# A change to a kernel

A Trainium2 kernel in Tile. Each change is traced through the code before it is run; then its result is given, and at the end why.

## The inputs

From the reference program:

~~~python
D_MODEL = 1024
BATCH = 1
SEQ = 1024
DEPTH = 1
N_MEM = 256
D_MIX = D_MODEL
ML_HEADS = 4
ML_DH = D_MIX // 2 // ML_HEADS
ML_W = ML_HEADS * ML_DH
ML_CHUNK = 64
CONV_W = 4
FX_HEADS = 8
FX_DH = (D_MIX - ML_W) // FX_HEADS
FX_W = FX_HEADS * FX_DH
Q_BLOCK = 128
X_HEADS = 4
X_DH = D_MODEL // X_HEADS
D_FF = 4 * D_MODEL
EPS = 1e-6
IN_SIZES = (2 * ML_W, ML_W, ML_W, ML_HEADS, ML_HEADS, FX_W, FX_W, FX_W, FX_HEADS)
IN_COLS = 4 * ML_W + 2 * ML_HEADS + 3 * FX_W + FX_HEADS
kernel_name = "hymba_mlstm_fox_hybrid"
_drawn_inputs = setup_inputs
def setup_inputs(seed: int = 0) -> dict:
    key = jax.random.key(seed)
    ks = jax.random.split(key, 24)
    f32 = jnp.float32
    def w(k, shape, fan_in):
        return jax.random.normal(k, shape, f32) * (fan_in ** -0.5)
    def gain(k, shape):
        return 1.0 + 0.1 * jax.random.normal(k, shape, f32)
    def small(k, shape):
        return 0.01 * jax.random.normal(k, shape, f32)
    return {
        "x": jax.random.normal(ks[0], (BATCH, SEQ, D_MODEL), f32),
        "mem": jax.random.normal(ks[1], (BATCH, N_MEM, D_MODEL), f32),
        "ln1": gain(ks[2], (DEPTH, D_MODEL)),
        "w_in": w(ks[3], (DEPTH, D_MODEL, IN_COLS), D_MODEL),
        "ml_conv_w": w(ks[4], (DEPTH, CONV_W, 2 * ML_W), CONV_W),
        "ml_conv_b": small(ks[5], (DEPTH, 2 * ML_W)),
        "ml_b_i": small(ks[6], (DEPTH, ML_HEADS)),
        "ml_b_f": 3.0 + 0.1 * jax.random.normal(ks[7], (DEPTH, ML_HEADS), f32),
        "ml_norm": gain(ks[8], (DEPTH, ML_W)),
        "fx_b_f": 3.0 + 0.1 * jax.random.normal(ks[9], (DEPTH, FX_HEADS), f32),
        "w_out": w(ks[10], (DEPTH, D_MIX, D_MODEL), D_MIX),
        "ln_x": gain(ks[11], (DEPTH, D_MODEL)),
        "ln_mem": gain(ks[12], (DEPTH, D_MODEL)),
        "w_xq": w(ks[13], (DEPTH, D_MODEL, D_MODEL), D_MODEL),
        "w_xkv": w(ks[14], (DEPTH, D_MODEL, 2 * D_MODEL), D_MODEL),
        "w_xo": w(ks[15], (DEPTH, D_MODEL, D_MODEL), D_MODEL),
        "ln2": gain(ks[16], (DEPTH, D_MODEL)),
        "w_ff1": w(ks[17], (DEPTH, D_MODEL, D_FF), D_MODEL),
        "w_ff2": w(ks[18], (DEPTH, D_FF, D_MODEL), D_FF),
        "ln_f": gain(ks[19], (D_MODEL,)),
    }
def setup_inputs(seed=0):
    import zlib
    import numpy as np
    out = dict(_drawn_inputs(seed))
    spreads = {}
    factors = {'ml_conv_b': 8.0,
     'ml_b_i': 64.0,
     'ml_b_f': 30.192,
     'fx_b_f': 31.696,
     'ln_x': 5.23,
     'ln_mem': 3.704}
    for name, (base, spread) in spreads.items():
        noise = np.random.default_rng([zlib.crc32(name.encode()), seed]).standard_normal(out[name].shape)
        drawn = base * np.exp(spread * noise) if base else spread * noise
        out[name] = __import__('jax').numpy.asarray(drawn.astype(out[name].dtype))
    for name, factor in factors.items():
        out[name] = (out[name] * factor).astype(out[name].dtype)
    return out
~~~

## The kernel

This version passes the check below. Parts that the changes do not touch are left out, as marked.

~~~python
from contextlib import ExitStack
import numpy as np
import concourse.bass as bass
import concourse.tile as tile
from concourse import mybir
from concourse._compat import with_exitstack
F32 = mybir.dt.float32
F32R = mybir.dt.float32r
AF = mybir.ActivationFunctionType
ALU = mybir.AluOpType
PSUM = bass.MemoryType.PSUM
DRAM = bass.MemoryType.DRAM
P = 128
T = 1024
TH = 512
D = 1024
KT = D // P
NM = 256
MLH = 4
FXH = 8
FXD = 64
XH = 4
# ... lines 23 to 25 left out
def log1p_poly(degree=11):
# ... lines 27 to 29 left out
    c = np.polynomial.chebyshev.Chebyshev.fit(x, np.log1p(x) / x, degree - 1, domain=[0, 1])
    return [float(v) for v in c.convert(kind=np.polynomial.Polynomial).coef[::-1]]
@with_exitstack
def hybrid_layer(ctx: ExitStack, tc: tile.TileContext, a: dict, out: bass.AP):
    nc = tc.nc
    v, s, g = nc.vector, nc.scalar, nc.gpsimd
    pool = ctx.enter_context(tc.tile_pool(name="sb", bufs=1))
    psum = ctx.enter_context(tc.tile_pool(name="ps", bufs=1, space=PSUM))
    dram = ctx.enter_context(tc.tile_pool(name="dr", bufs=1, space=DRAM))
    count = [0]
    def name(tag):
        count[0] += 1
        return f"{tag}_{count[0]}"
    def sb(tag, shape, bufs, dt=F32):
# ... lines 44 to 50 stand in the diff
    def z4():
# ... lines 52 to 74 stand in the diff
    causal = const("causal", [P, P], BF16)
    g.memset(causal, 0.0)
    g.affine_select(out=causal, in_=causal, pattern=[[-1, P]], compare_op=ALU.is_ge, fill=-BIG, base=0, channel_multiplier=1)
    half = const("half", [P, 8])
    g.memset(half, -0.5)
    vec = const("vec", [P, a["vec"].shape[1]])
    def split(hi, lo, src, scale=None):
        if scale is None:
            s.activation(hi, src, AF.Copy)
            v.tensor_tensor(out=lo, in0=src, in1=hi.bitcast(F32), op=ALU.subtract)
        else:
            s.activation(hi, src, AF.Copy, scale=scale)
            v.scalar_tensor_tensor(out=lo, in0=src, scalar=scale, in1=hi.bitcast(F32), op0=ALU.mult, op1=ALU.subtract)
    def weights(src):
        raw = sb("wr", [P, 1024], 2)
        load(raw, src)
        hi = sb("wh", [P, 1024], 3, F32R)
        lo = sb("wl", [P, 1024], 3, F32R)
        split(hi, lo, raw)
        return hi, lo
    def mm3(ps, w, x, first, last):
        nc.tensor.matmul(ps, w[1], x[0], start=first, stop=False)
        nc.tensor.matmul(ps, w[0], x[1], start=False, stop=False)
        nc.tensor.matmul(ps, w[0], x[0], start=False, stop=last)
    def both(pair, f):
        return f(pair[0]), f(pair[1])
    def rsqrt_cols(out_, sums, scale, n):
        var = col("var", n)
        v.tensor_scalar(out=var, in0=sums, scalar1=scale, scalar2=EPS, op0=ALU.mult, op1=ALU.add)
        y = col("y", n)
        g.tensor_tensor(out=y, in0=var, in1=half[:, :n], op=ALU.pow)
        t = col("t", n)
        v.tensor_tensor(out=t, in0=y, in1=y, op=ALU.mult)
        v.tensor_tensor(out=t, in0=t, in1=var, op=ALU.mult)
        v.tensor_scalar(out=t, in0=t, scalar1=-0.5, scalar2=1.5, op0=ALU.mult, op1=ALU.add)
        v.tensor_tensor(out=out_, in0=y, in1=t, op=ALU.mult)
    def spread(ps, cols, n):
        for t in range(n):
# ... lines 113 to 144 stand in the diff
    VEC = {}
    at = 0
    for n_, w_ in (("ln1", 8), ("ln_x", 8), ("ln_mem", 8), ("ln2", 8), ("ln_f", 8), ("conv_w", 32), ("conv_b", 8), ("ml_norm", 4), ("b_i", 1), ("b_f", 1)):
        VEC[n_] = at
        at += w_
# ... lines 150 to 170 stand in the diff
            w = both(weights(a["w_xv"][c, i]), lambda t: t.rearrange("p (k c) -> p k c", k=2))
            for t in range(2):
                for k in range(2 * i, 2 * i + 2):
                    x = (hm[:, 0, k, t * P : (t + 1) * P], hm[:, 1, k, t * P : (t + 1) * P])
                    mm3(pss[t], x, both(w, lambda z: z[:, k % 2]), k == 0, k == KT - 1)
# ... lines 176 to 201 stand in the diff
        n_ = src.stop - src.start
        split(wg[:, :, dst : dst + n_], wg[:, :, dst + 32 : dst + 32 + n_], wg_raw[:, :, src])
    lf = w4((GW, T))
    ii = w4((GW, T))
    for hf in range(2):
        ps = mm()
        for k in range(KT):
            for p_ in (1, 0):
# ... lines 210 to 218 stand in the diff
    poly = log1p_poly()
    q = w4((GW, T))
    v.tensor_scalar(out=q, in0=e, scalar1=poly[0], scalar2=poly[1], op0=ALU.mult, op1=ALU.add)
    v.tensor_tensor(out=q, in0=q, in1=e, op=ALU.mult)
    for c in poly[2:]:
        v.scalar_tensor_tensor(out=q, in0=q, scalar=c, in1=e, op0=ALU.add, op1=ALU.mult)
    v.scalar_tensor_tensor(out=lf, in0=lf, scalar=0.0, in1=q, op0=ALU.min, op1=ALU.subtract)
    on = w4((GW, T))
    g.memset(on, 1.0)
    cum = e
    v.tensor_tensor_scan(out=cum, data0=on, data1=lf, initial=0.0, op0=ALU.mult, op1=ALU.add)
# ... lines 230 to 232 left out
    v.tensor_tensor_scan(out=run[0:MLH], data0=rel[0:MLH], data1=rel[0:MLH], initial=0.0, op0=ALU.max, op1=ALU.max)
    top = lf
    v.tensor_tensor(out=top[0:MLH], in0=cum[0:MLH], in1=run[0:MLH], op=ALU.add)
    neg = on
    v.tensor_scalar(out=neg[0:MLH], in0=run[0:MLH], scalar1=-1.0, scalar2=None, op0=ALU.mult)
    rows = dram.tile([MLH, T], F32, name="rows")
    load(rows, neg[0:MLH])
# ... lines 240 to 246 stand in the diff
    decay = dram.tile([2, 2, GW, T], F32, name="decay")
    cut = (w4(dt=F32R)[:GW], w4(dt=F32R)[:GW])
    for sign in range(2):
        split(cut[0], cut[1], cum, 1.0 - 2.0 * sign)
        for p_ in range(2):
            load(decay[sign, p_], cut[p_].bitcast(F32))
    def token_major(w_src, sink):
        for c in range(2):
            ws = [both(weights(w_src[c, i]), lambda t: t.rearrange("p (k c) -> p k c", k=4)) for i in range(2)]
            for t in range(8):
                hf, tt = divmod(t, 4)
                ps = mm()[:, 0:256]
                for k in range(KT):
                    x = both(h[hf], lambda z: z[:, k, tt * P : (tt + 1) * P])
                    mm3(ps, x, both(ws[k // 4], lambda z: z[:, k % 4]), k == 0, k == KT - 1)
                sink(t, c, ps)
    def conv_silu(n, hi, lo):
        w = weights(a["w_in"][n])
# ... lines 265 to 271 stand in the diff
        for j in range(1, 4):
            v.scalar_tensor_tensor(out=y, in0=z[:, j : j + T], scalar=vec[:, cw + j : cw + j + 1], in1=y, op0=ALU.mult, op1=ALU.add)
        t = z[:, 0:T]
        s.activation(t, y, AF.Tanh, scale=0.5)
        v.scalar_tensor_tensor(out=y, in0=t, scalar=1.0, in1=y, op0=ALU.add, op1=ALU.mult)
        split(hi, lo, y, 0.5)
# ... lines 278 to 284 stand in the diff
        dens = col("dens", 8)
        sqs = col("sqs", 8)
        for hf in range(2):
            nmb = w2("a")
            load(nmb, rows[hd : hd + 1, hf * TH : hf * TH + TH].broadcast_to([P, TH]))
            num = ov_()
            acc = w2("b")
            last = 4 * hf + 3
# ... lines 293 to 299 stand in the diff
                s.activation(wt[:, c0:], nmb[:, c0:], AF.Exp, bias=gcol[:, j, hd : hd + 1])
                if j >= 4 * hf:
                    n_ = d0 * P + P - c0
                    g.affine_select(out=wt[:, c0 : c0 + n_], in_=wt[:, c0 : c0 + n_], pattern=[[1, n_]], compare_op=ALU.is_ge, fill=0.0, base=c0 - d0 * P, channel_multiplier=-1)
                v.scalar_tensor_tensor(out=wt[:, c0:], in0=sp[:, c0:], scalar=float(P) ** -0.5, in1=wt[:, c0:], op0=ALU.mult, op1=ALU.mult)
                wh, wl = w2("d", dt=F32R), w2("e", dt=F32R)
                split(wh[:, c0:], wl[:, c0:], wt[:, c0:])
                if j:
                    g.tensor_tensor(out=acc[:, c0:], in0=wt[:, c0:], in1=acc[:, c0:], op=ALU.add)
# ... lines 309 to 315 stand in the diff
            sum_cols(ps[:, 4:8], sq, 4)
            s.activation(dens[:, 4 * hf : 4 * hf + 4], ps[:, 0:4], AF.Abs)
            v.tensor_copy(sqs[:, 4 * hf : 4 * hf + 4], ps[:, 4:8])
            nums.append(nsb)
        v.tensor_tensor(out=dens, in0=dens, in1=emc[:, :, hd], op=ALU.max)
        rd = col("rd", 8)
        v.reciprocal(rd, dens)
        v.tensor_tensor(out=sqs, in0=sqs, in1=rd, op=ALU.mult)
        v.tensor_tensor(out=sqs, in0=sqs, in1=rd, op=ALU.mult)
# ... lines 325 to 331 stand in the diff
            v.scalar_tensor_tensor(out=y, in0=og[:, hf * TH : hf * TH + TH], scalar=1.0, in1=y, op0=ALU.add, op1=ALU.mult)
            yh, yl = w2("y", dt=F32R), y.bitcast(F32R)
            split(yh, yl, y, 0.5)
            load(mix[hf, 0, :, hd], yh.bitcast(F32))
            load(mix[hf, 1, :, hd], yl.bitcast(F32))
    fqk = dram.tile([2, 2, 4, P, T], F32, name="fqk")
# ... lines 338 to 351 stand in the diff
        k = (w4(dt=F32R), w4(dt=F32R))
        conv_silu(hd, *q)
# ... lines 354 to 362 stand in the diff
        if hd < MLH - 1:
            ready = ml_project(hd + 1)
        else:
            token_major(a["w_fv"], fv_sink)
        fx_project(0, hd)
        fx_project(1, hd)
    fv = []
    for t in range(8):
        o = w4(dt=F32R)
        load(o.bitcast(F32), fvd[t].rearrange("p a b -> p (a b)"))
        fv.append(o.rearrange("p (h c) -> p h c", h=FXH))
    stacks = []
    for _ in range(2):
        t = act().rearrange("p a b -> p (a b)").rearrange("p (i c) -> p i c", i=4)
        g.memset(t[0:FXD, 2:4].bitcast(F32), 0.0)
        g.memset(t[32:34, 2].bitcast(F32), 1.0)
        g.memset(t[0:2, 3].bitcast(F32), 1.0)
        stacks.append(t)
    def fx_load(hd):
        n, e = divmod(hd, 2)
        hs = stacks[hd % 2]
        rng = slice(e * FXD, e * FXD + FXD)
        lo_, up = slice(0, FXD), slice(FXD, P)
        for rows_, i, which, part in ((lo_, 0, 0, 0), (up, 0, 0, 1), (lo_, 1, 1, 0), (up, 1, 1, 0), (up, 2, 0, 0), (up, 3, 1, 1)):
# ... lines 387 to 495 stand in the diff
        load(kx.bitcast(F32), kxd[hd].rearrange("p e k c -> p (e k c)"))
        load(vx.bitcast(F32), vxd[hd].rearrange("p e m c -> p (e m c)"))
# ... lines 498 to 533 stand in the diff
            for m in range(2):
                mm3(ov, both(vx_parts, lambda z: z[:, m, kk * P : (kk + 1) * P]), pts[m], m == 0, m == 1)
            split(oh[:, n], ol[:, n], ov)
    os_ = []
    for hf in range(2):
        oh, ol = act(), act()
# ... lines 540 to 546 stand in the diff
            for _, _, ps in proj(weights(a["w_xo"][n]), os_, 1, order=[(hf, 0)]):
# ... lines 548 to 559 stand in the diff
        ws = {}
        order = [(n, hf) for n in range(4) for hf in range(2)]
        if b == 0:
            order = [(n, hf) for hf in range(2) for n in range(3)] + order[6:]
        for n, hf in order:
            if n not in ws:
# ... lines 566 to 578 stand in the diff
                at = n // 2
                w = both(weights(a["w_ff2"][b, at]), lambda t: t.rearrange("p (k c) -> p k c", k=4))
            ps = mm()
# ... lines 582 to 591 stand in the diff
            v.scalar_tensor_tensor(out=y, in0=x2[hf][:, k], scalar=vec[:, VEC["ln_f"] + k : VEC["ln_f"] + k + 1], in1=rb, op0=ALU.mult, op1=ALU.mult)
            load(out[:, k, hf * TH : hf * TH + TH], y)
def _layout(i):
    f = lambda n: np.asarray(i[n])
    fm = lambda x: np.ascontiguousarray(x.T.reshape(8, 128, -1).transpose(1, 0, 2))
    vc = lambda x: x.reshape(-1, 128).T
    w_in = f("w_in")[0]
    o = np.cumsum([0, 1024, 512, 512, 4, 4, 512, 512, 512, 8])
    part = lambda n: w_in[:, o[n] : o[n + 1]]
    stat = lambda w, c=128: np.ascontiguousarray(w.reshape(w.shape[0] // 128, 128, w.shape[1] // c, c).transpose(2, 1, 0, 3)).reshape(w.shape[1] // c, 128, -1)
    mov = lambda w: np.ascontiguousarray(w.reshape(4, 2, 128, 512).transpose(0, 2, 1, 3)).reshape(4, 128, 1024)
    mov4 = lambda w: np.ascontiguousarray(w.reshape(2, 4, 128, 2, 256).transpose(3, 0, 2, 1, 4)).reshape(2, 2, 128, 1024)
    pad = lambda x: np.pad(x, (0, 128 - x.size))[:, None]
    vec = np.concatenate(
        [vc(f(n).reshape(-1)) for n in ("ln1", "ln_x", "ln_mem", "ln2", "ln_f")]
        + [f("ml_conv_w")[0].reshape(4, 8, 128).transpose(2, 1, 0).reshape(128, 32)]
        + [vc(f("ml_conv_b")[0]), vc(f("ml_norm")[0]), pad(f("ml_b_i")[0]), pad(np.concatenate([f("ml_b_f")[0], f("fx_b_f")[0]]))],
        axis=1,
    )
    xkv = f("w_xkv")[0]
    return {
        "x": fm(f("x")[0]),
        "mem": fm(f("mem")[0]),
        "vec": np.ascontiguousarray(vec),
        "w_gate": np.ascontiguousarray(np.concatenate([part(3), part(4), part(8)], axis=1).reshape(8, 128, 16).transpose(1, 0, 2)),
        "w_in": np.concatenate([stat(part(n)) for n in (0, 2, 5, 6)]),
        "w_mv": mov4(part(1)),
        "w_fv": mov4(part(7)),
        "w_out": np.stack([stat(f("w_out")[0][512 * e : 512 * e + 512], 256) for e in range(2)]),
        "w_xq": stat(f("w_xq")[0]),
        "w_xk": stat(np.ascontiguousarray(xkv[:, :1024])),
        "w_xv": np.stack([mov(np.ascontiguousarray(xkv[:, 1024 + 512 * c : 1536 + 512 * c])) for c in range(2)]),
        "w_xo": stat(f("w_xo")[0]),
        "w_ff1": stat(f("w_ff1")[0]),
        "w_ff2": np.stack([stat(f("w_ff2")[0][512 * b : 512 * b + 512], 256) for b in range(8)]),
    }
def kernel(**inputs):
    import concourse.bacc as _bacc
    from concourse.bass_utils import run_bass_kernel_spmd as _run
    arrays = _layout(inputs)
    nc = _bacc.Bacc("TRN2", target_bir_lowering=False, num_devices=1)
    aps = {n: nc.dram_tensor(n, x.shape, mybir.dt.from_np(x.dtype), kind="ExternalInput").ap() for n, x in arrays.items()}
    out = nc.dram_tensor("out", [P, KT, T], F32, kind="ExternalOutput").ap()
# ... lines 635 to 638 left out
    return np.ascontiguousarray(y.transpose(2, 1, 0)).reshape(1, T, D)
~~~

## The check

Each version is built for the chip and then run in the instruction-level simulator with its race detector on. The run must end, and the outputs must be finite and agree with the reference within bounds. A version can fail by a data race, a semaphore race, a deadlock, NaN or inf, wrong values, a read of memory that it has not written, or a refusal by the build. The simulator fills memory that was never written with NaN and refuses most reads of bytes that still belong to an earlier tile. Tile gives a tile its slot at its first write; tiles of one tag take their slots in the order in which the code first writes them, while other ready work may be reordered; a deadlock over slots is found when the kernel is built.

## Change 1, to the kernel above

~~~diff
--- before.py
+++ after.py
@@ -44,7 +44,7 @@
         return pool.tile(shape, dt, tag=tag, name=name(tag), bufs=bufs)
     def act(dt=F32R):
         return sb("act", [P, 8, TH], 6, dt)
-    BUFS = dict(a=2, b=2, c=2, d=2, e=2, f=2, g=1, p=2, y=1)
+    BUFS = dict(a=1, b=2, c=2, d=2, e=2, f=2, p=2, y=1)
     def w4(shape=(P, 1024), dt=F32):
         t = sb("w4", [P, 1024], 9, dt)[: shape[0]]
         return t.rearrange("p (a b) -> p a b", b=shape[2]) if len(shape) == 3 else t
@@ -52,23 +52,30 @@
         return sb("z4", [P, T + 3], 2)
     def w2(tag, n=512, dt=F32, p=P):
         return sb("r_" + tag, [P, 512], BUFS[tag], dt)[:p, :n]
-    def col(tag, n=1, bufs=4):
+    def col(tag, n=1, bufs=3):
         return sb("c_" + tag, [P, 8], bufs)[:, :n]
+    def ps_tile(tag, bufs, width=512):
+        return psum.tile([P, width], F32, tag=tag, name=name(tag), bufs=bufs)
     def sc():
-        return psum.tile([P, 512], F32, tag="sc", name=name("sc"), bufs=3)
+        return ps_tile("sc", 2, 1024)
     def tp():
-        return psum.tile([P, 512], F32, tag="tp", name=name("tp"), bufs=2)
+        return ps_tile("tp", 2)
+    def ov_():
+        return ps_tile("ov", 1)
+    turn = [0]
+    banks = ["mm", "tp", "tp"]
     def mm():
-        return psum.tile([P, 512], F32, tag="mm", name=name("mm"), bufs=2)
-    def ov_():
-        return psum.tile([P, 512], F32, tag="ov", name=name("ov"), bufs=1)
+        turn[0] += 1
+        tag = banks[turn[0] % len(banks)]
+        return ps_tile(tag, 1 if tag == "mm" else 2)
     def const(n, shape, dt=F32):
         return pool.tile(shape, dt, tag=n, name=n, bufs=1)
     load = nc.sync.dma_start
-    ones = const("ones", [P, P])
+    ones = const("ones", [P, 1])
     g.memset(ones, 1.0)
     ident = const("ident", [P, P])
-    g.affine_select(out=ident, in_=ones, pattern=[[-1, P]], compare_op=ALU.is_equal, fill=0.0, base=0, channel_multiplier=1)
+    g.memset(ident, 1.0)
+    g.affine_select(out=ident, in_=ident, pattern=[[-1, P]], compare_op=ALU.is_equal, fill=0.0, base=0, channel_multiplier=1)
     BF16 = mybir.dt.bfloat16
     identb = const("identb", [P, P], BF16)
     v.tensor_copy(identb, ident)
@@ -113,32 +120,39 @@
             nc.tensor.matmul(ps[:, t * P : (t + 1) * P], cols[:, t : t + 1].broadcast_to([P, P]), ident, start=True, stop=True)
     def sum_cols(ps, src, n):
         for t in range(n):
-            nc.tensor.matmul(ps[:, t : t + 1], src[:, t * P : (t + 1) * P], ones[:, 0:1], start=True, stop=True)
-    def norm_spread(x, n=TH):
-        acc = w2("b", n)
+            nc.tensor.matmul(ps[:, t : t + 1], src[:, t * P : (t + 1) * P], ones, start=True, stop=True)
+    def square_sum(acc, x, first):
+        sq = acc if first else w2("c")
+        s.activation(sq, x, AF.Square)
+        if not first:
+            v.tensor_tensor(out=acc, in0=sq, in1=acc, op=ALU.add)
+    def rsqrt_row(acc, r, nt, parts=1):
+        ps = ov_()
+        for t in range(nt):
+            for e in range(parts):
+                at = (e * nt + t) * P
+                nc.tensor.matmul(ps[:, t : t + 1], acc[:, at : at + P], ones, start=e == 0, stop=e == parts - 1)
+        rsqrt_cols(r, ps[:, :nt], 1.0 / D, nt)
+        rb = ov_()
+        spread(rb, r, nt)
+        return rb[:, : nt * P]
+    def norm_spread(x):
+        acc = w2("b")
         for k in range(KT):
-            sq = acc if k == 0 else w2("c", n)
-            s.activation(sq, x[:, k], AF.Square)
-            if k:
-                v.tensor_tensor(out=acc, in0=sq, in1=acc, op=ALU.add)
-        nt = n // P
-        ps = tp()
-        sum_cols(ps, acc, nt)
-        r = col("r", nt)
-        rsqrt_cols(r, ps[:, :nt], 1.0 / D, nt)
-        rb = tp()
-        spread(rb, r, nt)
-        return rb
-    def norm_split(x, gain, hi, lo, n=TH):
-        rb = norm_spread(x, n)
+            square_sum(acc, x[:, k], k == 0)
+        return rsqrt_row(acc, col("r", 4), 4)
+    def norm_split(x, gain, hi, lo):
+        rb = norm_spread(x)
         for k in range(KT):
-            h = w2("f", n)
-            v.scalar_tensor_tensor(out=h, in0=x[:, k], scalar=vec[:, gain + k : gain + k + 1], in1=rb[:, :n], op0=ALU.mult, op1=ALU.mult)
+            h = w2("f")
+            v.scalar_tensor_tensor(out=h, in0=x[:, k], scalar=vec[:, gain + k : gain + k + 1], in1=rb, op0=ALU.mult, op1=ALU.mult)
             split(hi[:, k], lo[:, k], h)
-    def proj(w, x, tiles, kn=KT, order=None):
+    row = const("row", [P, T])
+    rcol = const("rcol", [P, 8])
+    def proj(w, x, tiles, kn=KT, order=None, into=None):
         wv = both(w, lambda t: t.rearrange("p (k c) -> p k c", k=kn))
         for half, n in order or [(hf, n) for n in range(tiles) for hf in range(2)]:
-            ps = mm()
+            ps = mm() if into is None else into
             for k in range(kn):
                 mm3(ps, both(wv, lambda t: t[:, k, n * P : (n + 1) * P]), both(x[half], lambda t: t[:, k]), k == 0, k == kn - 1)
             yield n, half, ps
@@ -150,21 +164,34 @@
     load(vec, a["vec"])
     kxd = dram.tile([XH, P, 2, 2, NM], F32, name="kxd")
     vxd = dram.tile([XH, P, 2, 2, NM], F32, name="vxd")
-    def mem_norm():
-        xm = act(F32).rearrange("p a b -> p (a b)")[:, : KT * NM].rearrange("p (k c) -> p k c", k=KT)
-        load(xm, a["mem"])
-        hm = act().rearrange("p a b -> p (a b)").rearrange("p (e k c) -> p e k c", e=2, k=KT)
-        norm_split(xm, VEC["ln_mem"], hm[:, 0], hm[:, 1], NM)
-        return hm
+    hmd = dram.tile([P, 2, KT, NM], F32, name="hmd")
+    row_m = const("row_m", [P, NM])
+    rcol_m = const("rcol_m", [P, 2])
+    def mem_prepare():
+        acc = w2("b")
+        for i in range(KT // 2):
+            raw = w2("f")
+            load(raw.rearrange("p (k c) -> p k c", k=2), a["mem"][:, 2 * i : 2 * i + 2])
+            square_sum(acc, raw, i == 0)
+            hi = w2("p", dt=F32R)
+            for e in range(2):
+                c = slice(e * NM, e * NM + NM)
+                gain = vec[:, VEC["ln_mem"] + 2 * i + e :][:, 0:1]
+                split(hi[:, c], raw[:, c].bitcast(F32R), raw[:, c], gain)
+            for p_, t in enumerate((hi.bitcast(F32), raw)):
+                load(hmd[:, p_, 2 * i : 2 * i + 2], t.rearrange("p (k c) -> p k c", k=2))
+        s.activation(row_m, rsqrt_row(acc, rcol_m, 2, 2), AF.Copy)
     def mem_keys(hm, n):
         w = both(weights(a["w_xk"][n]), lambda t: t.rearrange("p (k c) -> p k c", k=KT))
         ps = mm()
         for k in range(KT):
             mm3(ps[:, :NM], both(w, lambda t: t[:, k]), (hm[:, 0, k], hm[:, 1, k]), k == 0, k == KT - 1)
-        hi, lo = w2("p", NM, F32R), w2("p", NM, F32R)
-        split(hi, lo, ps[:, :NM])
+        lo = w2("p", NM)
+        v.tensor_tensor(out=lo, in0=ps[:, :NM], in1=row_m, op=ALU.mult)
+        hi = w2("p", NM, F32R)
+        split(hi, lo.bitcast(F32R), lo)
         load(kxd[n // 2, :, 0, n % 2], hi.bitcast(F32))
-        load(kxd[n // 2, :, 1, n % 2], lo.bitcast(F32))
+        load(kxd[n // 2, :, 1, n % 2], lo)
     def mem_values(hm, c):
         pss = [mm(), mm()]
         for i in range(4):
@@ -176,26 +203,24 @@
         for t in range(2):
             ps = pss[t]
             hi, lo = w2("p", dt=F32R), w2("p", dt=F32R)
-            split(hi, lo, ps)
+            split(hi, lo, ps, rcol_m[:, t : t + 1])
             for e in range(2):
                 load(vxd[2 * c + e, :, 0, t], hi[:, e * NM : (e + 1) * NM].bitcast(F32))
                 load(vxd[2 * c + e, :, 1, t], lo[:, e * NM : (e + 1) * NM].bitcast(F32))
-    hm = mem_norm()
+    wg_raw = z4()[:, : KT * 16].rearrange("p (k c) -> p k c", k=KT)
+    load(wg_raw, a["w_gate"])
     xs = [act(F32), act(F32)]
     h = [(act(), act()), (act(), act())]
-    for k in range(KT):
-        load(xs[0][:, k], a["x"][:, k, 0:TH])
-    for k in range(0, KT, 4):
-        load(xs[1][:, k : k + 4], a["x"][:, k : k + 4, TH:])
     for hf in range(2):
-        norm_split(xs[hf], VEC["ln1"], *h[hf])
-    for n in range(8):
-        mem_keys(hm, n)
-    for n in range(2):
-        mem_values(hm, n)
+        for k in range(KT):
+            load(xs[hf][:, k], a["x"][:, k, hf * TH : hf * TH + TH])
+    for hf in range(2):
+        acc = w2("b")
+        for k in range(KT):
+            split(h[hf][0][:, k], h[hf][1][:, k], xs[hf][:, k], vec[:, VEC["ln1"] + k :][:, 0:1])
+            square_sum(acc, xs[hf][:, k], k == 0)
+        s.activation(row[:, hf * TH : hf * TH + TH], rsqrt_row(acc, rcol[:, 4 * hf : 4 * hf + 4], 4), AF.Copy)
     GW = 12
-    wg_raw = z4()[:, : KT * 16].rearrange("p (k c) -> p k c", k=KT)
-    load(wg_raw, a["w_gate"])
     wg = w4((P, KT, P), F32R)
     g.memset(wg.bitcast(F32), 0.0)
     for src, dst in ((slice(0, 4), 0), (slice(4, 16), 64)):
@@ -210,9 +235,11 @@
                 nc.tensor.matmul(ps, wg[:, k], h[hf][p_][:, k], start=k == 0 and p_ == 1, stop=k == KT - 1 and p_ == 0)
         sl = slice(hf * TH, hf * TH + TH)
         for dst, q, b in ((ii, 0, "b_i"), (lf, 64, "b_f")):
-            t = w2("g", TH, p=GW)
+            t = w2("c", p=GW)
             s.activation(t, ps[q + 32 : q + 32 + GW], AF.Copy)
-            v.scalar_tensor_tensor(out=dst[:, sl], in0=ps[q : q + GW], scalar=vec[0:GW, VEC[b] : VEC[b] + 1], in1=t, op0=ALU.add, op1=ALU.add)
+            v.tensor_tensor(out=t, in0=ps[q : q + GW], in1=t, op=ALU.add)
+            v.tensor_tensor(out=t, in0=t, in1=row[:GW, sl], op=ALU.mult)
+            v.tensor_scalar(out=dst[:, sl], in0=t, scalar1=vec[0:GW, VEC[b] : VEC[b] + 1], scalar2=None, op0=ALU.add)
     e = w4((GW, T))
     s.activation(e, lf, AF.Abs)
     s.activation(e, e, AF.Exp, scale=-1.0)
@@ -240,7 +267,7 @@
     gcol = const("gcol", [P, 8, MLH])
     emc = const("emc", [P, 8, MLH])
     for dst, src in ((gcol, rel), (emc, top)):
-        tps = tp()
+        tps = ov_()
         for j in range(8):
             nc.tensor.transpose(tps[:, j * MLH : (j + 1) * MLH], src[0:MLH, j * P : (j + 1) * P], ident[:MLH, :MLH])
         s.activation(dst.rearrange("p a b -> p (a b)"), tps[:, : 8 * MLH], AF.Copy if dst is gcol else AF.Exp, scale=1.0 if dst is gcol else -1.0)
@@ -265,7 +292,7 @@
         z = z4()
         g.memset(z[:, 0:3], 0.0)
         for _, hf, ps in proj(w, h, 1):
-            s.activation(z[:, 3 + hf * TH : 3 + hf * TH + TH], ps, AF.Copy)
+            v.tensor_tensor(out=z[:, 3 + hf * TH : 3 + hf * TH + TH], in0=ps, in1=row[:, hf * TH : hf * TH + TH], op=ALU.mult)
         y = z4()[:, :T]
         cw = VEC["conv_w"] + 4 * n
         v.tensor_scalar(out=y, in0=z[:, 0:T], scalar1=vec[:, cw : cw + 1], scalar2=vec[:, VEC["conv_b"] + n : VEC["conv_b"] + n + 1], op0=ALU.mult, op1=ALU.add)
@@ -278,7 +305,7 @@
     mix = dram.tile([2, 2, P, KT, TH], F32, name="mix")
     mv = (act(), act())
     def mv_sink(t, c, ps):
-        split(mv[0][:, t, c * 256 : c * 256 + 256], mv[1][:, t, c * 256 : c * 256 + 256], ps)
+        split(mv[0][:, t, c * 256 : c * 256 + 256], mv[1][:, t, c * 256 : c * 256 + 256], ps, rcol[:, t : t + 1])
     def ml_head(hd, q, k, og):
         fac = col("fac", 8)
         nums = []
@@ -293,7 +320,9 @@
             for j in range(last + 1):
                 d0 = max(0, j - 4 * hf)
                 c0 = min(d0 * P, 256)
-                sp = sc()
+                if j % 2 == 0:
+                    spp = sc()
+                sp = spp[:, j % 2 * 512 : j % 2 * 512 + 512]
                 ks = both(k, lambda z: z[:, j * P : (j + 1) * P])
                 mm3(sp[:, c0:], ks, both(q, lambda z: z[:, hf * TH + c0 : hf * TH + TH]), True, True)
                 wt = acc if j == 0 else w2("c")
@@ -309,7 +338,7 @@
                 mm3(num[:, c0:], both(mv, lambda z: z[:, j, hd * P : (hd + 1) * P]), (wh[:, c0:], wl[:, c0:]), j == 0, j == last)
             nsb = w2("f")
             s.activation(nsb, num, AF.Copy)
-            sq = w2("g")
+            sq = w2("c")
             s.activation(sq, num, AF.Square)
             ps = sc()
             sum_cols(ps[:, 0:4], acc, 4)
@@ -325,7 +354,7 @@
         rsqrt_cols(fac, sqs, 1.0 / P, 8)
         v.tensor_tensor(out=fac, in0=fac, in1=rd, op=ALU.mult)
         for hf in range(2):
-            fb = sc()
+            fb = sc()[:, :TH]
             spread(fb, fac[:, 4 * hf : 4 * hf + 4], 4)
             y = nums[hf]
             v.scalar_tensor_tensor(out=y, in0=y, scalar=vec[:, VEC["ml_norm"] + hd : VEC["ml_norm"] + hd + 1], in1=fb, op0=ALU.mult, op1=ALU.mult)
@@ -338,14 +367,16 @@
     def fx_project(which, n):
         w = weights(a["w_in"][12 + 4 * which + n])
         for _, hf, ps in proj(w, h, 1):
-            hi, lo = w2("p", dt=F32R), w2("p", dt=F32R)
-            split(hi, lo, ps, FXD ** -0.5 if which == 0 else None)
+            lo = w2("p")
+            v.scalar_tensor_tensor(out=lo, in0=ps, scalar=1.0 if which else FXD ** -0.5, in1=row[:, hf * TH : hf * TH + TH], op0=ALU.mult, op1=ALU.mult)
+            hi = w2("p", dt=F32R)
+            split(hi, lo.bitcast(F32R), lo)
             load(fqk[which, 0, n, :, hf * TH : hf * TH + TH], hi.bitcast(F32))
-            load(fqk[which, 1, n, :, hf * TH : hf * TH + TH], lo.bitcast(F32))
+            load(fqk[which, 1, n, :, hf * TH : hf * TH + TH], lo)
     fvd = dram.tile([8, P, 2, 512], F32, name="fvd")
     def fv_sink(t, c, ps):
         o = w2("p", dt=F32R).rearrange("p (h c) -> p h c", h=4)
-        split(o[:, :, 0:FXD], o[:, :, FXD:], ps.rearrange("p (h c) -> p h c", h=4))
+        split(o[:, :, 0:FXD], o[:, :, FXD:], ps.rearrange("p (h c) -> p h c", h=4), rcol[:, t : t + 1])
         load(fvd[t, :, c], o.rearrange("p h c -> p (h c)").bitcast(F32))
     def ml_project(hd):
         q = (w4(dt=F32R), w4(dt=F32R))
@@ -354,9 +385,12 @@
         conv_silu(MLH + hd, *k)
         og = w4()
         for _, hf, ps in proj(weights(a["w_in"][8 + hd]), h, 1):
-            s.activation(og[:, hf * TH : hf * TH + TH], ps, AF.Tanh, scale=0.5)
+            o = og[:, hf * TH : hf * TH + TH]
+            v.tensor_tensor(out=o, in0=ps, in1=row[:, hf * TH : hf * TH + TH], op=ALU.mult)
+            s.activation(o, o, AF.Tanh, scale=0.5)
         return q, k, og
     token_major(a["w_mv"], mv_sink)
+    mem_prepare()
     ready = ml_project(0)
     for hd in range(MLH):
         ml_head(hd, *ready)
@@ -387,109 +421,108 @@
             load(hs[rows_, i].bitcast(F32), fqk[which, part, n, rng, :])
         for at_, i, sign in ((0, 2, 0), (32, 3, 1)):
             load(hs[at_ : at_ + 2, i].bitcast(F32), decay[sign, :, MLH + hd, :])
-    def fx_head(hd, om):
-        e = hd % 2
-        rng = slice(e * FXD, e * FXD + FXD)
-        qs, kh, qs2, kl = (stacks[e][:, i] for i in range(4))
-        for hf in range(2):
-            pt = act(F32).rearrange("p a b -> p (a b)").rearrange("p (i c) -> p i c", i=4)
-            for d in range(4):
-                i = 4 * hf + d
-                wid = (i + 1) * P
-                npc = 1 if wid <= 512 else 2
-                pw = wid // npc
-                it = slice(i * P, (i + 1) * P)
-                mx, den, rden = col("mx", 2), col("den", 2), col("rden")
-                sps = []
-                for b in range(npc):
-                    sp = sc()
-                    pc = max(pw, 256)
-                    cols = slice(b * pw, b * pw + pc)
-                    nc.tensor.matmul(sp[:, :pc], qs2[:, it], kl[:, cols], start=True, stop=False)
-                    nc.tensor.matmul(sp[:, :pc], qs[:, it], kh[:, cols], start=False, stop=b < npc - 1)
-                    if b == npc - 1:
-                        nc.tensor.matmul(sp[:, pw - P : pw], identb, causal, start=False, stop=True)
-                    v.tensor_reduce(out=mx[:, b : b + 1], in_=sp[:, :pw], axis=mybir.AxisListType.X, op=ALU.max, negate=True)
-                    sps.append(sp)
-                if npc == 2:
-                    v.tensor_tensor(out=mx[:, 0:1], in0=mx[:, 0:1], in1=mx[:, 1:2], op=ALU.min)
-                for b in range(npc):
-                    s.activation(pt[:, d, b * pw : (b + 1) * pw], sps[b][:, :pw], AF.Exp, bias=mx[:, 0:1], accum_out=den[:, b : b + 1])
-                if npc == 2:
-                    v.tensor_tensor(out=den[:, 0:1], in0=den[:, 0:1], in1=den[:, 1:2], op=ALU.add)
-                v.reciprocal(rden, den[:, 0:1])
-                g.tensor_scalar(out=pt[:, d, :wid], in0=pt[:, d, :wid], scalar1=rden, scalar2=1.0, op0=ALU.mult, op1=ALU.mult)
-            last = 4 * hf + 3
-            ov = ov_()
-            for j in range(last + 1):
-                d0 = max(0, j - 4 * hf)
-                c0 = min(d0 * P, 256)
-                ps = tp()
-                for d in range(d0, 4):
-                    nc.tensor.transpose(ps[:, d * P : (d + 1) * P], pt[:, d, j * P : (j + 1) * P], ident)
-                ph, pl = w2("d", dt=F32R), w2("e", dt=F32R)
-                if d0 == 3:
-                    g.memset(ph[:, 256:384].bitcast(F32), 0.0)
-                    g.memset(pl[:, 256:384].bitcast(F32), 0.0)
-                split(ph[:, d0 * P :], pl[:, d0 * P :], ps[:, d0 * P :])
-                vt = fv[j][:, hd]
-                nc.tensor.matmul(ov[:, c0:], vt, pl[:, c0:], start=j == 0, stop=False)
-                nc.tensor.matmul(ov[:, c0:], vt, ph[:, c0:], start=False, stop=j == last)
-            t = w2("g")
-            s.activation(t[0:FXD], ov[FXD:], AF.Copy)
-            v.tensor_tensor(out=om[hf][rng], in0=ov[0:FXD], in1=t[0:FXD], op=ALU.add)
+    def fx_scores(hd, hf):
+        qs, kh, qs2, kl = (stacks[hd % 2][:, i] for i in range(4))
+        pt = act(F32).rearrange("p a b -> p (a b)").rearrange("p (i c) -> p i c", i=4)
+        for d in range(4):
+            i = 4 * hf + d
+            wid = (i + 1) * P
+            it = slice(i * P, (i + 1) * P)
+            mx, den, rden = col("mx"), col("den"), col("rden")
+            sp = sc()
+            for c0 in range(0, wid, 512):
+                c1 = min(c0 + 512, wid)
+                c2 = max(c1, c0 + 256)
+                nc.tensor.matmul(sp[:, c0:c2], qs2[:, it], kl[:, c0:c2], start=True, stop=False)
+                nc.tensor.matmul(sp[:, c0:c2], qs[:, it], kh[:, c0:c2], start=False, stop=c1 < wid)
+            nc.tensor.matmul(sp[:, wid - P : wid], identb, causal, start=False, stop=True)
+            v.tensor_reduce(out=mx, in_=sp[:, :wid], axis=mybir.AxisListType.X, op=ALU.max, negate=True)
+            s.activation(pt[:, d, :wid], sp[:, :wid], AF.Exp, bias=mx, accum_out=den)
+            v.reciprocal(rden, den)
+            g.tensor_scalar(out=pt[:, d, :wid], in0=pt[:, d, :wid], scalar1=rden, scalar2=1.0, op0=ALU.mult, op1=ALU.mult)
+        return pt
+    def fx_values(hd, hf, pt, om):
+        rng = slice(hd % 2 * FXD, hd % 2 * FXD + FXD)
+        last = 4 * hf + 3
+        ov = ov_()
+        for j in range(last + 1):
+            d0 = max(0, j - 4 * hf)
+            c0 = min(d0 * P, 256)
+            ps = tp()
+            for d in range(d0, 4):
+                nc.tensor.transpose(ps[:, d * P : (d + 1) * P], pt[:, d, j * P : (j + 1) * P], ident)
+            ph, pl = w2("d", dt=F32R), w2("e", dt=F32R)
+            if d0 == 3:
+                g.memset(ph[:, 256:384].bitcast(F32), 0.0)
+                g.memset(pl[:, 256:384].bitcast(F32), 0.0)
+            split(ph[:, d0 * P :], pl[:, d0 * P :], ps[:, d0 * P :])
+            vt = fv[j][:, hd]
+            nc.tensor.matmul(ov[:, c0:], vt, pl[:, c0:], start=j == 0, stop=False)
+            nc.tensor.matmul(ov[:, c0:], vt, ph[:, c0:], start=False, stop=j == last)
+        t = w2("c")
+        s.activation(t[0:FXD], ov[FXD:], AF.Copy)
+        v.tensor_tensor(out=om[hf][rng], in0=ov[0:FXD], in1=t[0:FXD], op=ALU.add)
     x1d = dram.tile([2, P, KT, TH], F32, name="x1d")
-    def mix_load(k0):
-        out_ = []
-        for hf in range(2):
-            t = act().rearrange("p (e k) c -> p e k c", e=2)
-            for p_ in range(2):
-                load(t[:, p_].bitcast(F32), mix[hf, p_, :, k0 : k0 + 4])
-            out_.append((t[:, 0], t[:, 1]))
-        return out_
+    def mix_load(k0, hf):
+        t = act().rearrange("p (e k) c -> p e k c", e=2)
+        for p_ in range(2):
+            load(t[:, p_].bitcast(F32), mix[hf, p_, :, k0 : k0 + 4])
+        return t[:, 0], t[:, 1]
     def out_proj(part, src, hf, sink):
         for c in range(4):
             w = both(weights(a["w_out"][part, c]), lambda t: t.rearrange("p (k c) -> p k c", k=4))
             for e in range(2):
-                for hf_ in hf:
-                    ps = mm()
-                    for k in range(4):
-                        mm3(ps, both(w, lambda t: t[:, k, e * P : (e + 1) * P]), both(src[hf_], lambda t: t[:, k]), k == 0, k == 3)
-                    sink(2 * c + e, hf_, ps)
+                ps = mm()
+                for k in range(4):
+                    mm3(ps, both(w, lambda t: t[:, k, e * P : (e + 1) * P]), both(src, lambda t: t[:, k]), k == 0, k == 3)
+                sink(2 * c + e, hf, ps)
     def half_sink(n, hf, ps):
         t = w2("p")
         load(t, a["x"][:, n, hf * TH : hf * TH + TH])
         v.tensor_tensor(out=t, in0=ps, in1=t, op=ALU.add)
         load(x1d[hf, :, n], t)
+    hm = act().rearrange("p a b -> p (a b)").rearrange("p (e k c) -> p e k c", e=2, k=KT)
+    load(hm.bitcast(F32), hmd)
+    mix_ml = mix_load(0, 0)
+    banks[:] = ["mm"]
     fx_load(0)
-    for hd in range(FXH):
-        if hd + 1 < FXH:
-            fx_load(hd + 1)
-        if hd % 2 == 0:
+    fx_load(1)
+    groups = [(hd, hf) for hd in range(FXH) for hf in range(2)]
+    pts = {groups[0]: fx_scores(*groups[0])}
+    for at, (hd, hf) in enumerate(groups):
+        if at + 1 < len(groups):
+            pts[groups[at + 1]] = fx_scores(*groups[at + 1])
+        if hf and hd + 2 < FXH:
+            fx_load(hd + 2)
+        if hd % 2 == 0 and hf == 0:
             om = [w2("f"), w2("f")]
-        fx_head(hd, om)
+        fx_values(hd, hf, pts.pop((hd, hf)), om)
         if hd % 2:
-            for hf in range(2):
-                hi, lo = w2("p", dt=F32R), om[hf].bitcast(F32R)
-                split(hi, lo, om[hf])
-                load(mix[hf, 0, :, MLH + hd // 2], hi.bitcast(F32))
-                load(mix[hf, 1, :, MLH + hd // 2], lo.bitcast(F32))
-    out_proj(0, mix_load(0), (0, 1), half_sink)
-    mix_fx = mix_load(MLH)
-    x1 = []
+            hi, lo = w2("y", dt=F32R), om[hf].bitcast(F32R)
+            split(hi, lo, om[hf])
+            load(mix[hf, 0, :, MLH + hd // 2], hi.bitcast(F32))
+            load(mix[hf, 1, :, MLH + hd // 2], lo.bitcast(F32))
+    for n in range(8):
+        mem_keys(hm, n)
+    for n in range(2):
+        mem_values(hm, n)
+    out_proj(0, mix_ml, 0, half_sink)
+    out_proj(0, mix_load(0, 1), 1, half_sink)
+    banks[:] = ["mm", "tp", "tp"]
+    mix_fx = [mix_load(MLH, hf) for hf in range(2)]
+    h2 = []
     for hf in range(2):
-        y = act(F32)
+        hi, lo = act(), act()
+        acc = w2("b")
         def full_sink(n, hf, ps):
             t = w2("p")
             load(t, x1d[hf, :, n])
-            v.tensor_tensor(out=y[:, n], in0=ps, in1=t, op=ALU.add)
-            load(x1d[hf, :, n], y[:, n])
-        out_proj(1, mix_fx, (hf,), full_sink)
-        x1.append(y)
-    h2 = []
-    for hf in range(2):
-        hi, lo = act(), act()
-        norm_split(x1[hf], VEC["ln_x"], hi, lo)
+            v.tensor_tensor(out=t, in0=ps, in1=t, op=ALU.add)
+            load(x1d[hf, :, n], t)
+            split(hi[:, n], lo[:, n], t, vec[:, VEC["ln_x"] + n :][:, 0:1])
+            square_sum(acc, t, n == 0)
+        out_proj(1, mix_fx[hf], hf, full_sink)
+        s.activation(row[:, hf * TH : hf * TH + TH], rsqrt_row(acc, col("r", 4), 4), AF.Copy)
         h2.append((hi, lo))
     def cross_head(hd, hf, oh, ol):
         kx, vx = w4(dt=F32R), w4(dt=F32R)
@@ -498,36 +531,32 @@
         kx, vx = (t.rearrange("p (e k c) -> p e k c", e=2, k=2) for t in (kx, vx))
         vx_parts = (vx[:, 0], vx[:, 1])
         q = []
+        qp = sc()
         for kk in range(2):
             t = w4(dt=F32R).rearrange("p (e c) -> p e c", e=2)
-            for _, _, ps in proj(weights(a["w_xq"][2 * hd + kk]), h2, 1, order=[(hf, 0)]):
-                split(t[:, 0], t[:, 1], ps, 1.0 / 16.0)
+            for _, _, ps in proj(weights(a["w_xq"][2 * hd + kk]), h2, 1, order=[(hf, 0)], into=qp[:, kk * TH : kk * TH + TH]):
+                qf = w2("f")
+                v.scalar_tensor_tensor(out=qf, in0=ps, scalar=1.0 / 16.0, in1=row[:, hf * TH : hf * TH + TH], op0=ALU.mult, op1=ALU.mult)
+                split(t[:, 0], t[:, 1], qf)
             q.append((t[:, 0], t[:, 1]))
         pts = [(w2("d", dt=F32R), w2("e", dt=F32R)) for _ in range(2)]
-        for ip in range(2):
-            pr = w2("a")
-            den, rden, mxc = col("den", 2), col("rden", 2), col("mx", 2)
-            sp = sc()
-            for ii_ in range(2):
-                tok = slice((2 * ip + ii_) * P, (2 * ip + ii_ + 1) * P)
-                for kk in range(2):
-                    n = 2 * hd + kk
-                    mm3(sp[:, ii_ * NM : (ii_ + 1) * NM], both(q[kk], lambda z: z[:, tok]), (kx[:, 0, kk], kx[:, 1, kk]), kk == 0, kk == 1)
-            v.tensor_reduce(out=mxc, in_=sp.rearrange("p (h c) -> p h c", h=2), axis=mybir.AxisListType.X, op=ALU.max, negate=True)
-            for ii_ in range(2):
-                c = slice(ii_ * NM, (ii_ + 1) * NM)
-                s.activation(pr[:, c], sp[:, c], AF.Exp, bias=mxc[:, ii_ : ii_ + 1], accum_out=den[:, ii_ : ii_ + 1])
-            v.reciprocal(rden, den)
-            for ii_ in range(2):
-                c = slice(ii_ * NM, (ii_ + 1) * NM)
-                g.tensor_scalar(out=pr[:, c], in0=pr[:, c], scalar1=rden[:, ii_ : ii_ + 1], scalar2=1.0, op0=ALU.mult, op1=ALU.mult)
+        pr = z4()[:, :T].rearrange("p (i c) -> p i c", i=4)
+        den, rden, mxc = col("den", 4), col("rden", 4), col("mx", 4)
+        sp = sc().rearrange("p (i c) -> p i c", i=4)
+        for i in range(4):
+            for kk in range(2):
+                mm3(sp[:, i], both(q[kk], lambda z: z[:, i * P : (i + 1) * P]), (kx[:, 0, kk], kx[:, 1, kk]), kk == 0, kk == 1)
+        v.tensor_reduce(out=mxc, in_=sp, axis=mybir.AxisListType.X, op=ALU.max, negate=True)
+        for i in range(4):
+            s.activation(pr[:, i], sp[:, i], AF.Exp, bias=mxc[:, i : i + 1], accum_out=den[:, i : i + 1])
+        v.reciprocal(rden, den)
+        for i in range(4):
+            g.tensor_scalar(out=pr[:, i], in0=pr[:, i], scalar1=rden[:, i : i + 1], scalar2=1.0, op0=ALU.mult, op1=ALU.mult)
+        for m in range(2):
             ps = tp()
-            for m in range(2):
-                for ii_ in range(2):
-                    nc.tensor.transpose(ps[:, (2 * m + ii_) * P : (2 * m + ii_ + 1) * P], pr[:, ii_ * NM + m * P : ii_ * NM + (m + 1) * P], ident)
-            for m in range(2):
-                th, tl = pts[m]
-                split(th[:, ip * 256 : ip * 256 + 256], tl[:, ip * 256 : ip * 256 + 256], ps[:, m * 256 : m * 256 + 256])
+            for i in range(4):
+                nc.tensor.transpose(ps[:, i * P : (i + 1) * P], pr[:, i, m * P : (m + 1) * P], ident)
+            split(*pts[m], ps)
         for kk in range(2):
             n = 2 * hd + kk
             ov = ov_()
@@ -540,7 +569,8 @@
         for hd in range(XH):
             cross_head(hd, hf, oh, ol)
         os_.append((oh, ol))
-    x2 = []
+    x2, h3 = [], []
+    banks[:] = ["mm", "tp", "tp"]
     for hf in range(2):
         y = act(F32)
         for n in range(KT):
@@ -548,12 +578,10 @@
                 t = w2("p")
                 load(t, x1d[hf, :, n])
                 v.tensor_tensor(out=y[:, n], in0=ps, in1=t, op=ALU.add)
+        hi, lo = act(), act()
+        norm_split(y, VEC["ln2"], hi, lo)
+        h3.append((hi, lo))
         x2.append(y)
-    h3 = []
-    for hf in range(2):
-        hi, lo = act(), act()
-        norm_split(x2[hf], VEC["ln2"], hi, lo)
-        h3.append((hi, lo))
     NB = 8
     def ff_up(b):
         us = [(w4(dt=F32R), w4(dt=F32R)) for _ in range(4)]
@@ -566,13 +594,13 @@
                 ws[n] = weights(a["w_ff1"][4 * b + n])
             for _, _, ps in proj(ws[n], h3, 1, order=[(hf, 0)]):
                 sl = slice(hf * TH, hf * TH + TH)
-                r = w2("a")
+                r = w2("b")
                 s.activation(r, ps, AF.Relu)
                 v.tensor_tensor(out=r, in0=r, in1=r, op=ALU.mult)
                 split(us[n][0][:, sl], us[n][1][:, sl], r)
         return us
-    def ff_down(b, us):
-        order = [(n, hf) for n in range(KT) for hf in range(2)] if b < NB - 1 else [(n, hf) for hf in range(2) for n in range(KT)]
+    def ff_down(b, us, halves):
+        order = [(n, hf) for n in range(KT) for hf in halves]
         at = None
         for n, hf in order:
             if at != n // 2:
@@ -582,10 +610,11 @@
             for k in range(4):
                 mm3(ps, both(w, lambda t: t[:, k, (n % 2) * P : (n % 2 + 1) * P]), both(us[k], lambda t: t[:, hf * TH : hf * TH + TH]), k == 0, k == 3)
             v.tensor_tensor(out=x2[hf][:, n], in0=ps, in1=x2[hf][:, n], op=ALU.add)
-    for b in range(NB):
-        us = ff_up(b)
-        ff_down(b, us)
+    for b in range(NB - 1):
+        ff_down(b, ff_up(b), (0, 1))
+    us = ff_up(NB - 1)
     for hf in range(2):
+        ff_down(NB - 1, us, (hf,))
         rb = norm_spread(x2[hf])
         for k in range(KT):
             y = w2("f")
~~~

### Trace

1. The diff in order, without judgement.
 - `BUFS`: `a` 2 to 1, `g` dropped. `col` default 4 to 3.
 - PSUM: `sc` becomes 2 tiles of 1024 columns, `tp` 2, `ov` 1, and `mm()` rotates over the mutable list `banks`, with one slot for tag "mm".
 - `ones` shrinks to [P, 1]; `ident` is set and selected in place.
 - New `square_sum`, `rsqrt_row`, `row`, `rcol`; `proj` gains `into`.
 - `mem_norm` becomes `mem_prepare` (DRAM `hmd`, `row_m`, `rcol_m`); `mem_keys` and `mem_values` scale late.
 - ln1 scale moves behind the projections (gates, conv, fx, og, sinks).
 - `ml_head`: two score tiles per `sc()`.
 - `fx_head` splits into `fx_scores` and `fx_values`, pipelined over `groups`; `banks[:] = ["mm"]` holds during this and the memory work.
 - `out_proj` takes one half; `full_sink` prepares `h2` directly.
 - `cross_head` scores four tiles at once; `ln2` fused; `ff_down` by halves.

2. PSUM total: `sc` 2 x 2 banks, `tp` 2, `ov` 1, `mm` 1, so 8 of 8. `ps_tile(tag, 1 if tag == "mm" else 2)` agrees with `tp()`, which also gives 2.

3. Does SBUF still fit? Per partition: act 6 x 16384 = 98304; w4 9 x 4096 = 36864; z4 2 x 4108, padded to 4128, = 8256; wr 8192; wh and wl 24576; `r_` tags 14 x 2048 = 28672; eleven col tags (var, y, t, r, dens, sqs, rd, fac, mx, den, rden) x 3 x 32 = 1056. Constants padded to 32: ones 32, ident 512, identb 256, causal 256, half 32, vec 86 columns as 352, gcol 128, emc 128, row 4096, rcol 32, row_m 1024, rcol_m 32, total 6880. Sum 212800. The Trainium skill's SBUF page leaves about 208 KiB, 212992 bytes. It fits narrowly on the printed tags; a few lines are left out.

4. Is `w2("g")` still called? The printed calls become `w2("c")`, so no key is missing among them. `w2("a")` survives in `ml_head` as `nmb` with one slot: each half finishes its `Exp` reads before the next half's load, which only waits.

5. `fx_scores` widths. i=0: wid 128, c0=0, c1=128, c2=256; causal at 0:128. i=4: wid 640, trips 0:512 and 512:768, causal at 512:640. i=7: 0:512, 512:1024, causal at 896:1024. Each matmul stays in one 2 KiB bank, and each bank receives its own `start=True`. The reduce and exp read only :wid, all written. `den` has one column for one exp. This closes.

6. `ml_head`: j=0 allocates `spp`, j=1 uses columns 512:1024, j=2 allocates again; both halves restart at j=0. The halves lie in different banks, so a start in one cannot clear the other.

7. `mem_prepare`: `acc` [P,512] holds squares of two k-rows side by side; `rsqrt_row(acc, rcol_m, 2, 2)` reads at = 0, 256 for t=0 and 128, 384 for t=1, start on e=0 only. The square of `raw` is traced before the in-place split. `vec[:, ...][:, 0:1]` is a [P,1] scalar. `row_m` is [P,256] from `rb[:, :256]`, written before `mem_keys`. This closes.

8. `rsqrt_row` with one `ov` slot: `ps` is last read by the `var` operation, then `rb` is first written by `spread`, which depends on that chain. No cycle. GpSimd touches only `var`, `half` and `y`, all SBUF.

9. act slots (6) in the fx phase: stacks 2, `hm`, `mix_ml`, and at most two `pt`. The last access of a `pt`, in its `fx_values`, frees one before the score call two groups later needs it. Exactly 6. Before that, xs 2 and h 4, then `mv` 2 reuses xs. No cycle there.

10. Now callers of `mm()` while `banks` is `["mm"]`. `turn % 1` is 0, so each call returns tag "mm" with bufs=1. `mem_keys` takes one tile per n, reads it into `lo`, and moves on. `out_proj` takes one per output tile, with its sink reading it. `mem_values` is different: `pss = [mm(), mm()]`. Can both live in one slot?

11. Run `mem_values(hm, 0)`. i=0, t=0: `pss[0]` is first written at k=0 and takes the only slot. i=0, t=1: `pss[1]` is first written at k=0 and needs the same slot, which returns only after the last access of `pss[0]`, namely `split(hi, lo, ps, rcol_m[...])` after i=3, k=7.

12. Could reordering save it, by running all of `pss[0]` for i=0..3 first? Those matmuls need four weight pairs. `weights` gives `wh` and `wl` 3 slots each. Pairs i=0, 1, 2 fill them. The pair for i=3 needs the i=0 pair released, and its accessors include `mm3(pss[1], ...)` at k=0, 1, which waits for the slot of `pss[0]`. `pss[0]` in turn needs the i=3 pair for k=6, 7. The circle is: pss[1] on pss[0]'s release, pss[0] on weights i=3, weights i=3 on weights i=0's release, weights i=0 on pss[1]. No order breaks it.

13. Is `banks` widened before this call? The list is set to `["mm"]` before `fx_load(0)`, and `banks[:] = ["mm", "tp", "tp"]` follows only after both `out_proj(0, ...)` calls. The `mem_values` loop lies between them. In the old code tag mm had bufs=2, which held both tiles.

14. Remaining places. `cross_head`: `qp` takes one `sc`, `sp` the other; `qp` is read out by `qf`. Halves of `qp` are separate banks. `z4` slots serve `pr`. `ff_down` by halves re-reads `us`, which stay live in 8 of 9 w4 slots. Nothing there comes earlier than step 12.

15. Weighing: space fits narrowly, values and banks close where printed, and the slot circle in `mem_values` is independent of schedule. Since slots are assigned while the kernel is built, the forecast is a deadlock found at the build, over the single "mm" slot and the three weight slots.

Verdict before the run: it deadlocks (chance of passing: 3 in 100).

### Result

The version deadlocked.

~~~text
DeadlockException: Deadlock detected!
Tile wh_1241_6110 (needed by I-6112, InstActivation from kernel.py::90) is waiting for a slot of tag 'wh' of pool 'sb' (bufs=3); all of that tag's slots are held by wh_1232_6056, wh_1235_6074, wh_1238_6092.
Tile mm_1230_6053 (needed by I-6066, InstMatmult from kernel.py::103) is waiting for a slot of tag 'mm' of pool 'ps' (bufs=1); all of that tag's slots are held by mm_1229_6052.
Tile wr_1252_6162 (needed by I-6163, InstDMACopy from kernel.py::97) is waiting for a slot of tag 'wr' of pool 'sb' (bufs=2); all of that tag's slots are held by wr_1240_6108, wr_1249_6144.
If the tiles on a line above must be live at the same time, raise bufs= for their tag or give some of them another tag.
  line 664, in kernel: with tile.TileContext(nc, schedule_with_timeline_sim=True) as tc:
~~~

## Trying a fix

Step 12 found this fault. `mm_1230_6053` is `pss[1]` waiting on `mm_1229_6052`, `pss[0]`; `wh_1232_6056`, `wh_1235_6074` and `wh_1238_6092` are pairs 0 to 2, and `wh_1241_6110` is pair 3. One accumulator must finish and be read out before the other starts.

~~~diff
--- before.py
+++ after.py
@@ -194,13 +194,11 @@
         load(kxd[n // 2, :, 1, n % 2], lo)
     def mem_values(hm, c):
-        pss = [mm(), mm()]
-        for i in range(4):
-            w = both(weights(a["w_xv"][c, i]), lambda t: t.rearrange("p (k c) -> p k c", k=2))
-            for t in range(2):
+        for t in range(2):
+            ps = mm()
+            for i in range(4):
+                w = both(weights(a["w_xv"][c, i]), lambda z: z.rearrange("p (k c) -> p k c", k=2))
                 for k in range(2 * i, 2 * i + 2):
                     x = (hm[:, 0, k, t * P : (t + 1) * P], hm[:, 1, k, t * P : (t + 1) * P])
-                    mm3(pss[t], x, both(w, lambda z: z[:, k % 2]), k == 0, k == KT - 1)
-        for t in range(2):
-            ps = pss[t]
+                    mm3(ps, x, both(w, lambda z: z[:, k % 2]), k == 0, k == KT - 1)
             hi, lo = w2("p", dt=F32R), w2("p", dt=F32R)
             split(hi, lo, ps, rcol_m[:, t : t + 1])
~~~

Each accumulator now takes all eight k tiles and is split before the next is first written, so one `mm` slot suffices and no weight pair waits for a second accumulator. The sums keep their order. The weights are loaded again for the second token tile, but tile space is unchanged. The attention keeps its banks. The remaining risk is a later fault that the build had not reached, or the narrow space count; the act counts after this point close. Chance of passing: 88 in 100.

The patched version passed the check.

The run confirms that a single "mm" slot serves `mem_values` once its tiles follow one another, and that no later deadlock was hidden; the patched version was not run on a chip. The patch cures the fault. It gives up sharing a weight pair between both token tiles: 16 pairs are made, not 8. "One accumulator must finish" is too strong: `pss = [mm(), tp()]` would hold both, untested. No other printed caller holds two `mm()` tiles.

## Why change 1 failed

Tiles that must be live together need that many slots of their tag, or slots of different tags; the message's closing advice gives this rule. Reordering cannot help when each tile's release depends on work that waits for the other. Before the change, tag "mm" had `bufs=2`, which held both tiles of `mem_values`, so each weight pair could be read for both and released.

On a chip. The build stops while the instructions are being ordered, so no program exists and nothing reaches a chip.

The trace in hindsight. The forecast was right. Step 12 decided it, and step 13 rightly places the narrowed `banks` around the call. The SBUF sum of step 3 recounts to 212800 bytes, narrowly under the page's about 208 KiB; it and step 4 rest partly on left-out lines. The patched version adds no pool tag or slot and it builds and passes, which settles the space doubt and the closings for PSUM banks, `act` slots and `rsqrt_row` in steps 2, 5, 6, 8 and 9 as far as the check goes.

To carry over. When a change cuts the slots of a tag or narrows a rotating list of tags, find each caller that interleaves more tiles from it than there are slots left, and count the slots of other tags, here the weights, that its loop keeps alive until the first tile is released.
